# A change to a kernel

A Trainium2 kernel in raw Bass. Each change is traced through the code before it is run; then its result is given, and at the end why.

## The inputs

From the reference program:

~~~python
D_MODEL = 1024
BATCH = 1
SEQ = 512
DEPTH = 1
CHUNK = 64
D_MIX = D_MODEL
D_A = D_MIX // 2
D_B = D_MIX - D_A
H_A = 8
DH_A = D_A // H_A
H_B = 8
DH_B = D_B // H_B
SGU_BLOCK = 128
Q_BLOCK = 128
D_FF = 2816
N_SUB = 3
OFF_Z_A = 0
OFF_Q = 2 * D_A
OFF_K = OFF_Q + D_B
OFF_V = OFF_K + D_B
OFF_F = OFF_V + D_B
N_IN = OFF_F + H_B
EPS = 1e-6
NEG_INF = -1e30
_first_inputs = first_inputs
_narrow_inputs = first_inputs
D_MIX_2 = D_MODEL
D_RWKV = D_MIX_2 // 2
D_CONV = D_MIX_2 - D_RWKV
HEAD_SIZE = 64
N_HEADS = D_RWKV // HEAD_SIZE
LORA_W = 64
LORA_A = 64
LORA_G = 128
CONV_WIDTH = 31
D_SHIFT = 3 * D_RWKV + LORA_W + LORA_A + LORA_G
D_IN = D_SHIFT + 2 * D_CONV
RMS_EPS = 1e-6
GN_EPS = 64e-5
LN_EPS = 1e-5
DECAY_SCALE = math.exp(-0.5)
_first_inputs_2 = second_inputs
_narrow_inputs_2 = second_inputs
DEPTH_3 = 2
ROPE_THETA = 10000.0
A_HEADS = D_MODEL // 128
A_HEAD_DIM = 64
D_A_3 = A_HEADS * A_HEAD_DIM
IDX_HEADS = 8
IDX_DIM = 32
TOPK_MAX = 256
B_HEADS = D_MODEL // 256
def setup_inputs(seed=0):
    out = dict(first_inputs(seed))
    for name, value in second_inputs(seed + 1).items():
        if name != "x":
            out[name + "_2"] = value
    for name, value in third_inputs(seed + 2).items():
        if name != "x":
            out[name + "_3"] = value
    return out
def setup_inputs(seed=0):
    import zlib
    import numpy as np
    out = dict(_drawn_inputs(seed))
    spreads = {}
    factors = {'ffn1_norm_post_2': 2.754,
     'g_mix_3': 8.0,
     'lam_q1_3': 8.0,
     'lam_k1_3': 8.0,
     'lam_q2_3': 8.0,
     'lam_k2_3': 8.0,
     'g_subln_3': 25.296,
     'g_ffn_3': 8.0,
     'g_final_3': 8.881}
    for name, (base, spread) in spreads.items():
        noise = np.random.default_rng([zlib.crc32(name.encode()), seed]).standard_normal(out[name].shape)
        drawn = base * np.exp(spread * noise) if base else spread * noise
        out[name] = jnp.asarray(drawn.astype(out[name].dtype))
    for name, factor in factors.items():
        out[name] = (out[name] * factor).astype(out[name].dtype)
    return out
~~~

## The kernel

This version passes the check below. Parts that the changes do not touch are left out, as marked.

~~~python
from contextlib import ExitStack
import numpy as np
import concourse.bass as bass
from concourse import mybir
F32 = mybir.dt.float32
F32R = mybir.dt.float32r
BF16 = mybir.dt.bfloat16
ACT = mybir.ActivationFunctionType
ALU = mybir.AluOpType
AX = mybir.AxisListType.X
P = 128
S = 512
D = 1024
KD = D // P
# ... lines 15 to 25 left out
ORDER = [4, 5, 6, 7, 0, 1, 2, 3]
EPS = 1e-6
BIG = 1.0e30
# ... lines 29 to 33 left out
    def add(self, name, k=1):
        self.n[name] = self.n.get(name, 0) + k
        return self.n[name]
class Chain:
    def __init__(self, eng, sem):
        self.eng, self.sem, self.n = eng, sem, 0
    def __call__(self, ins):
        self.n += 1
        ins.then_inc(self.sem, 1)
        self.eng.wait_ge(self.sem, self.n)
    def mark(self, ins):
        self.n += 1
        ins.then_inc(self.sem, 1)
# ... lines 47 to 63 left out
def whole_plan():
    return dict(ada=True, final="g_final", subs=[
# ... lines 66 to 76 left out
def build_program(nc, T, plan):
# ... lines 78 to 81 left out
    with ctx:
# ... lines 83 to 86 left out
        A = sb("A", [P, KF, S])
# ... lines 88 to 93 left out
        ONES = sb("ONES", [P, P])
        PV = sb("PV", [P, T["pv"].shape[1]])
# ... lines 96 to 101 left out
        with nc.sbuf_tensor("HH", [P, KD, S], F32R) as HH, nc.sbuf_tensor("HL", [P, KD, S], F32R) as HL, \
# ... lines 103 to 105 left out
        Y, SQ = A[:, 0:KD, :], A[:, KD:2 * KD, :]
        PS = [ctx.enter_context(nc.psum_tensor(f"PS{b}", [P, S], F32)) for b in range(8)]
        cols, cn = T["cols"], T["cncols"]
        sems = {}
        def sem(name):
            if name not in sems:
                sems[name] = ctx.enter_context(nc.semaphore(name))
            return sems[name]
        def col(name, m, n=1):
            for what, at in (("shift", 0), ("pre", KD), ("post", 2 * KD)):
                if name.startswith(what) and name[len(what):].isdigit():
                    c = int(name[len(what):]) * 3 * KD + at + m
                    return CV[:, c:c + n]
            return PV[:, cols[name] + m:cols[name] + m + n]
        def const(name, n=P, rows=slice(0, P)):
            return CN[rows, cn[name]:cn[name] + n]
        EPS_COL = PV[:, cols["eps"]:cols["eps"] + 1]
        raw_loaded = [sem("raw_loaded0"), sem("raw_loaded1")]
# ... lines 124 to 130 stand in the diff
        sq_added = sem("sq_added")
        sq_done, stat_done, ln_done = sem("sq_done"), sem("stat_done"), sem("ln_done")
        r0_done, r_done = sem("r0_done"), sem("r_done")
        y_evac, x_done, t_ready = sem("y_evac"), sem("x_done"), sem("t_ready")
        hh_done, hl_done, out_done = sem("hh_done"), sem("hl_done"), sem("out_done")
        silu_done, act_ready = sem("silu_done"), sem("act_ready")
        gate_scaled, up_scaled = sem("gate_scaled"), sem("up_scaled")
        ah_done, al_done = sem("ah_done"), sem("al_done")
        stored = sem("stored")
        N_PARAMS = 2 * 16
        def ada_raw(a):
            n = a % ADA_SLOTS
# ... lines 143 to 148 stand in the diff
            else:
                n = a - ADA_FIRST
                eng.wait_ge(ada_loaded[n % ADA_SLOTS], 16 * (n // ADA_SLOTS + 1) + 16 // ADA_SLOTS * i)
        def out_wait(eng, t, sub, j):
            if sub["kind"] == "ffn":
                if j < KD - 1:
                    eng.wait_ge(out_done, t("out") + j + 1)
                else:
                    eng.wait_ge(w_used, t("w"))
            elif j % 2 == 0:
                eng.wait_ge(out_done, t("out") + j // 2 + 1)
            else:
                eng.wait_ge(w_used, t("w") - 3 + j // 2)
        def post_copies(s):
            return (4, 5, 6) if plan["ada"] and s == 0 else (4, 5)
        def deferred(s):
            return 0 < s < len(plan["subs"]) and plan["subs"][s]["kind"] == "ffn" and plan["subs"][s]["shift"] is None
# ... lines 166 to 179 left out
        IDB, MKC, MKB = (sb(n, [P, P], BF16) for n in ("IDB", "MKC", "MKB"))
# ... lines 181 to 207 left out
        def turn_plan(pairs, beside):
# ... lines 209 to 214 left out
            last = {n: max(x for x, y in enumerate(turns) if y[1] == n) for n in range(len(pairs))}
            return slots, turns, last
        def turn_bank(t, slots, key):
            return PS[TURN_BANKS[(t("slots") + slots.index(key)) % 2]]
        def pe_attention(pe, t, pairs, before_scores=lambda n: None, before_turns=lambda: None, beside={}, add=None,
# ... lines 220 to 226 left out
            def additions(pair, x, i):
                added = pair["added"](x, i)
                for a, (left, right, c0) in enumerate(added):
                    last = nc.tensor.matmul(score_bank(x, i)[:, c0:c0 + right.shape[-1]], left, right, start=False,
                                            stop=a == len(added) - 1)
# ... lines 232 to 255 left out
            def free_bank(key):
                s = slots.index(key)
# ... lines 258 to 262 left out
            def turn(n, k):
# ... lines 264 to 276 left out
                released.append((pt_evac, e0 + turns.index(("turn", n, k)) + 1))
            def attend(n):
# ... lines 279 to 286 left out
                for a, b in enumerate((0, 1, 3, 2)):
                    if b in needs:
                        pe.wait_ge(pt_evac, e0 + turns.index(("turn", n, needs[b])) + 1)
# ... lines 290 to 311 left out
        def act_attention(act, t, pairs, beside={}, between=lambda n: None, after_scores=lambda n: None):
            g0, e0 = t("pairs"), t("turns_done")
            slots, turns, last_turn = turn_plan(pairs, beside)
            def exps(n, part):
# ... lines 316 to 323 left out
                for i in PARTS[part]:
                    for x in range(2):
                        c = STAT_AT[i][x]
                        last = nc.scalar.activation(probs(pair, g, x, i), score_bank(x, i), ACT.Exp,
                                                    bias=ATT[:, g % 2, 1, c:c + 1], scale=pair["scale"],
                                                    accum_out=ATT[:, g % 2, 2, c:c + 1])
                last.then_inc(exp_done, 1)
            def copy_turned(n, k):
                if ("turn", n, k) not in slots:
                    return
                e = e0 + turns.index(("turn", n, k))
# ... lines 335 to 341 left out
                nc.scalar.activation(to, src, ACT.Copy).then_inc(pt_evac, 1)
# ... lines 343 to 355 left out
        def dve_attention(dve, t, pairs, chain, beside={}, between=lambda n: None, meanwhile=lambda n: None, weighed=lambda n: None):
            g0 = t("pairs")
            slots, turns, _ = turn_plan(pairs, beside)
            def maxima(n, part):
# ... lines 360 to 368 left out
                nc.vector.tensor_scalar(ATT[:, g % 2, 1, PART_STATS[part]], ATT[:, g % 2, 0, PART_STATS[part]], -pair["scale"],
# ... lines 370 to 418 left out
        def pe_token_unit(pe, t, h, w, u, banks, free=lambda i: None, order=range(NT)):
            h["unit_arrives"](w + u)
            wh, wl = (x[:, (w + u) % 2, :].rearrange("p (k c) -> p k c", k=4) for x in (WH, WL))
            for n, i in enumerate(order):
# ... lines 423 to 433 left out
        def act_token_blocks(act, t, used, evacuate, order=range(NT)):
            tokens = t.add("tokens", TOKEN_BLOCKS) - TOKEN_BLOCKS
            for n, i in enumerate(order):
# ... lines 437 to 454 left out
        def pairs_fox():
            def pair(m):
                def added(x, i):
# ... lines 458 to 460 left out
                return dict(two=True, q=lambda i: Q1[:, m, i * P:(i + 1) * P], k=lambda w: K1[:, m, 0:w], added=added, scale=1.0,
                            v=lambda x, k: VA1[:, k, (2 * m + x) * 64:(2 * m + x + 1) * 64], dest=YB1[:, m, :], minus=None, p=PB1)
            return [pair(m) for m in range(4)]
        def pool_mix1(pool):
            if plan["ada"]:
# ... lines 466 to 471 left out
        def pe_mix1(pe, t, sub, h):
# ... lines 473 to 510 left out
            def sums_before(n):
                if n == 0:
                    pe.wait_ge(r_done, t("norms"))
                if n == 3:
                    h["norm"](4, bank=PS[1], part=(0, 1))
            pe_attention(pe, t, pairs_fox(), before_attend=sums_before, after_first=lambda: h["norm"](4, bank=PS[BANK_O]))
            h["norm"](4, bank=PS[1], part=(2, 3))
            t.add("w", 11)
        def act_mix1(act, t, sub, h):
# ... lines 520 to 523 left out
            chain(nc.scalar.activation(F1, PS[0][0:8, :], ACT.Identity, bias=PV[0:8, cols["fox_b"]:cols["fox_b"] + 1]))
# ... lines 525 to 537 left out
            for n in (5, 6):
                done(n)
                for c in range(2):
                    m = 2 * (n - 5) + c
                    nc.scalar.activation(Q1[:, m, :], PS[(9 + m) % 8][:], ACT.Copy, scale=0.125).then_inc(proj_evac, 1)
                split(w + n + 2)
                if n == 5:
# ... lines 545 to 547 left out
                    nc.scalar.activation(ST1[:, :, 8], ST1[:, :, 8], ACT.Exp, scale=-0.5).then_inc(ln_r0, 1)
                    chain(nc.scalar.activation(F2, F2, ACT.Exp, scale=-1.0))
                    nc.scalar.activation(F2, F2, ACT.Ln, bias=1.0).then_inc(lf_done, 1)
            for n in (7, 8):
                done(n)
                for c in range(2):
                    m = 2 * (n - 7) + c
                    nc.scalar.activation(K1[:, m, :], PS[(13 + m) % 8][:], ACT.Copy).then_inc(proj_evac, 1)
# ... lines 556 to 558 left out
            for m in range(4):
                act.wait_ge(ya_ready, m + 1)
                nc.scalar.activation(SQ[:, m, :], YA1[:, m, :], ACT.Square).then_inc(sq_done, 1)
            act_token_blocks(act, t, w + 11, lambda i: nc.scalar.activation(
                VA1[:, i, :], PS[(17 + i) % 8][:], ACT.Copy).then_inc(proj_evac, 1), (3, 0, 1, 2))
            t.add("w", 11)
            split(w + 12)
            def square(m):
                act.wait_ge(pv_evac, m + 1)
                nc.scalar.activation(SQ[:, m, :], YB1[:, m, :], ACT.Square).then_inc(sq_done, 1)
# ... lines 569 to 658 left out
        SC_AT = {1: 0, 2: 256, 3: 640}
# ... lines 660 to 677 left out
        MARK = -3.0e38
# ... lines 679 to 688 left out
        DOTS_AFTER = {x: DOTS[3 * n:3 * n + 3] for n, x in enumerate(SLOTS3)}
# ... lines 690 to 693 left out
        def turns_of(u):
            return [(n, r) for n, r in enumerate(ROPED) if r[0] == u]
# ... lines 696 to 699 left out
        BANK3 = {key: 6 + n % 2 for n, key in enumerate(AUX3)}
# ... lines 701 to 706 left out
        def pair_diff(hd):
            return dict(two=False, q=lambda i: QB3[:, hd, i * P:(i + 1) * P], k=lambda w: KB3[:, hd, 0:w],
                        added=lambda x, i: [(IDB[:], MKB[:], i * P)], scale=0.125, v=lambda x, k: VB3[:, k, hd * P:(hd + 1) * P],
                        dest=OB3[:, hd, :], minus=LAM[:, 7:8], p=PB3, floor=FLOOR[:, :, hd])
        def pair_dsa(m):
            return dict(two=True, q=lambda i: QA3[:, m, i * P:(i + 1) * P], k=lambda w: KA3[:, m, 0:w],
                        added=lambda x, i: [(IDB[:], MK3[:, SC_AT[i]:SC_AT[i] + (i + 1) * P] if i else MKB[:], 0)],
                        scale=0.125, v=lambda x, k: VA3[:, k, (2 * m + x) * 64:(2 * m + x + 1) * 64],
# ... lines 715 to 720 left out
        def pool_mix3(pool, name):
# ... lines 722 to 728 left out
            for n, (_, c, size, to) in enumerate(ROPED):
# ... lines 730 to 736 left out
        def pe_mix3(pe, t, sub, h):
# ... lines 738 to 745 left out
            def aux(key):
                n = AUX3.index(key)
                if n >= 2:
                    kind, before = AUX3[n - 2]
                    if kind == "dots":
                        pe.wait_ge(dots_read, dots0 + DOTS.index(before) + 1)
# ... lines 752 to 786 left out
            nc.tensor.matmul(aux(("lambda", 0))[:, 0:2], ONES[:], LAM[:, 0:2], start=True, stop=True).then_inc(lam_sum, 1)
# ... lines 788 to 813 left out
            def sums_of_squares(bank, _):
                pe.wait_ge(sub_squared, t.add("sub", 4))
                for j in range(4):
                    nc.tensor.matmul(bank[32 * j:32 * j + 32, :], ONES[:, 0:32], SQ[:, j, :], start=True, stop=False)
# ... lines 818 to 836 left out
        def act_mix3(act, t, sub, h):
            w, split, turns0, dots0 = t("w"), h["split"], t("turns"), t("dots")
            def read_dots(u, c):
                for i, hd in DOTS_AFTER.get((u, c), []):
                    n = dots0 + DOTS.index((i, hd)) + 1
# ... lines 842 to 844 left out
                    nc.scalar.activation(SG[:, n % 2, 0:(i + 1) * P], PS[BANK3["dots", (i, hd)]][:, 0:(i + 1) * P],
                                         ACT.Relu, scale=float(32 ** -0.5)).then_inc(dots_read, 1)
            def token_blocks(u):
                act_token_blocks(act, t, w + u + 1, lambda i: nc.scalar.activation(
                    TOKENS3[u][0][:, i, :], PS[bank3(PROJ3[u][i])][:], ACT.Copy).then_inc(proj_evac, 1))
            for u in range(U3 - 1):
# ... lines 851 to 859 left out
                for c, j in enumerate(PROJ3[u]):
                    ps = PS[bank3(j)]
                    if u == 0 and c == 1:
                        ins = nc.scalar.activation(IW3, ps[0:8, :], ACT.Copy, scale=float(8 ** -0.5))
                    else:
                        n = [(r[0], r[1]) for r in ROPED].index((u, c))
                        if turns0 + n >= 3:
                            act.wait_ge(roped, turns0 + n - 2)
                        ins = nc.scalar.activation(TURN3[n % 3], ps[:], ACT.Copy)
                    ins.then_inc(proj_evac, 1)
# ... lines 870 to 872 left out
                if u == 1:
                    act.wait_ge(iw_turned, t.add("iw"))
                    nc.scalar.activation(W3[:].rearrange("p i h -> p (i h)"), PS[BANK3["weights", 0]][:, 0:8 * NT], ACT.Copy)\
# ... lines 876 to 880 left out
            def sub_square(j):
                act.wait_ge(pv_evac, g0 + j + 1)
                nc.scalar.activation(SQ[:, j, :], OB3[:, j, :], ACT.Square).then_inc(sub_squared, 1)
# ... lines 884 to 886 left out
            def last_block(i):
                nc.scalar.activation(VB3[:, i, :], PS[bank3(PROJ3[13][i])][:], ACT.Copy).then_inc(proj_evac, 1)
            def beside_scores(n):
# ... lines 890 to 892 left out
                if n == 7:
                    act.wait_ge(sub_read, t.add("sub_read"))
                    h["chain"](nc.scalar.activation(R0[:], V[:], ACT.Ln))
                    nc.scalar.activation(R0[:], R0[:], ACT.Exp, scale=-0.5).then_inc(sub_r0, 1)
# ... lines 897 to 918 left out
        def dve_mix3(dve, t, sub, h):
# ... lines 920 to 922 left out
            lam = cols[f"lam{layer}"]
            nc.vector.tensor_tensor(LAM[:, 0:2], PV[:, lam:lam + 2], PV[:, lam + 2:lam + 4], ALU.mult).then_inc(lam_in, 1)
# ... lines 925 to 936 left out
            def weigh(i, hd):
                n = dots0 + DOTS.index((i, hd)) + 1
                dve.wait_ge(dots_read, n)
                relu, weight = SG[:, n % 2, 0:(i + 1) * P], W3[:, i, hd:hd + 1]
                if hd == 0:
                    ins = nc.vector.tensor_scalar(scores(i), relu, weight, None, ALU.mult)
                else:
                    ins = nc.vector.scalar_tensor_tensor(scores(i), relu, weight, scores(i), ALU.mult, ALU.add)
                ins.then_inc(weighed, 1)
# ... lines 946 to 948 left out
            def take(i, n):
                chain(nc.vector.max(M8[:], scores(i)))
                chain(nc.vector.match_replace(scores(i), M8[:], scores(i), MARK))
                if n == TOPK // 8 - 1:
                    ins = nc.vector.tensor_scalar(MK3[:, SC_AT[i]:SC_AT[i] + (i + 1) * P], scores(i), MARK / 2, -BIG,
                                                  ALU.is_gt, ALU.mult)
                    if i == 3:
                        ins.then_inc(keys_taken, 1)
# ... lines 957 to 1048 left out
        act_steps = [("low rank",)] + [("sig d", m) for m in range(4)] + [("sig a", m) for m in range(4)] \
            + [("kk raw",), ("kk sq",), ("kk r0",), ("t2",), ("rkb",), ("inverse",), ("decays",)] + [("bonus", m) for m in range(4)]
        dve_steps = [("cols",)] + [("sums", m) for m in range(4)] + [("kk v",), ("kk root",), ("k2",), ("rk",), ("kk",)] \
# ... lines 1052 to 1105 left out
        step_at = {e: {k: n + 1 for n, k in enumerate(x)} for e, x in (("pe", pe_steps), ("act", act_steps), ("dve", dve_steps))}
        def stepper(eng, name):
            order = {"pe": pe_steps, "act": act_steps, "dve": dve_steps}[name]
            at = [0]
            def raise_(ins, *key, landed=True):
                assert order[at[0]] == key, (order[at[0]], key)
                at[0] += 1
                ins.then_inc(step_sem[name], 1)
# ... lines 1114 to 1143 left out
        def pe_mix2(pe, t, sub, h):
# ... lines 1145 to 1148 left out
            for u in range(U2):
# ... lines 1150 to 1164 left out
                elif u == 7:
                    after("act", "kk sq")
# ... lines 1167 to 1198 left out
        def pe_pairs(pe, raise_, after):
            mm = nc.tensor.matmul
            def products(m, a):
# ... lines 1202 to 1210 left out
                for b in range(2):
                    for n in range(NT):
                        for c, to in enumerate(CHUNK_ROWS):
                            tk = slice(n * P + c * CH, n * P + (c + 1) * CH)
                            for par, ro in enumerate(CHUNK_ROWS):
# ... lines 1216 to 1257 left out
            def read_queries(m):
# ... lines 1259 to 1263 left out
                for n in range(NT):
                    for par, to in enumerate(CHUNK_ROWS):
                        for c, rows in enumerate(CHUNK_ROWS):
                            last = mm(tile(fill(c)[to, :], n), tz(par, n, 0, rows), au(m, par, 2, n, rows), start=True, stop=True)
                raise_(last, "r", m)
            def local_values(m):
                for n in range(NT):
                    for part in range(2):
                        for par, to in enumerate(CHUNK_ROWS):
                            for c, rows in enumerate(CHUNK_ROWS):
# ... lines 1274 to 1276 left out
            def merges(m):
                after("act", "yl", m)
                for n in range(NT):
                    for x in range(3):
                        for par, to in enumerate(CHUNK_ROWS):
                            for c, rows in enumerate(CHUNK_ROWS):
# ... lines 1283 to 1368 left out
            for m in range(4):
                last = mm(PS[6][:], ONES[:], C2[:, m, :], start=m == 0, stop=m == 3)
# ... lines 1371 to 1378 left out
            for m in range(4):
                last = mm(PS[6][:], ONES[:], SQC2[:, m, :], start=m == 0, stop=m == 3)
# ... lines 1381 to 1398 left out
        def act_mix2(act, t, sub, h):
# ... lines 1400 to 1403 left out
            def evacuate(u):
                for c in range(2):
                    q = 2 * (u - 4) + c
                    ac(chunk_of(q), PS[unit_banks(u)[c]][:], ACT.Copy, scale=OM2[:, mu_of(q):mu_of(q) + 1]).then_inc(proj_evac, 1)
            for u in range(U2):
# ... lines 1409 to 1416 left out
                if u == 4:
                    after("dve", "cols")
# ... lines 1419 to 1427 left out
                elif u == 6:
# ... lines 1429 to 1432 left out
                    for m in range(4):
                        act.wait_ge(shifted, 3 + m)
                        last = ac(KK2[:, m, :], K2[:, m, :], ACT.Copy, scale=col("k_k", m))
                    raise_(last, "kk raw")
# ... lines 1437 to 1439 left out
                    raise_(last, "kk sq")
                elif u == 7:
                    after("dve", "kk v")
                    h["chain"](ac(R0[:], R[:], ACT.Ln))
                    raise_(ac(R0[:], R0[:], ACT.Exp, scale=-0.5), "kk r0", landed=False)
                    after("pe", "kk")
                    for m in range(4):
                        last = ac(TMP2[m], B2[:, m, :], ACT.Identity, scale=col("k_a", m), bias=OM2[:, 14 + m:15 + m])
                    raise_(last, "t2", landed=False)
                    for m in range(4):
                        last = ac(RKB2[:, m * P:(m + 1) * P], const("blocks"), ACT.Copy, scale=col("r_k", m))
                    raise_(last, "rkb", landed=False)
                    raise_(ac(INV2, DEC2, ACT.Exp, scale=DECAY), "inverse")
                    raise_(ac(DEC2, DEC2, ACT.Exp, scale=-DECAY), "decays", landed=False)
                elif u == 9:
                    for m in range(4):
                        after("pe", "bonus", m)
                        raise_(ac(BV2[m], PS[BONUS_BANK[m]][:], ACT.Copy), "bonus", m, landed=False)
            split(w + U2 + 1)
            t.add("w", U2)
            def take(to, src, *key):
                raise_(ac(to, src, ACT.Copy), *key, landed=False)
            def chunks(x, c):
                return x.rearrange("p (n c t) -> p n c t", c=2, t=CH)[:, :, c, :]
            def local_values(m):
                after("dve", "r", m)
                for c in range(2):
                    last = ac(chunks(V2[:, m, :], c), fill(c)[:, 4 * CH:8 * CH].rearrange("p (n t) -> p n t", t=CH), ACT.Copy)
                raise_(last, "yl", m, landed=False)
            def merges(m):
                after("pe", "mg", m)
                for c, dest in enumerate((B2, KK2)):
                    last = ac(dest[:, m, :], fill(c)[:], ACT.Copy)
# ... lines 1473 to 1495 left out
            def root(key):
# ... lines 1497 to 1499 left out
                raise_(ac(r0, r0, ACT.Exp, scale=-0.5), "root", key)
# ... lines 1501 to 1517 left out
        def dve_mix2(dve, t, sub, h):
# ... lines 1519 to 1523 left out
            raise_(v.tensor_scalar(OM2[:, 0:14], col("mu", 0, 14), -1.0, 1.0, ALU.mult, ALU.add), "cols")
# ... lines 1525 to 1562 left out
            for u in range(U2):
# ... lines 1564 to 1582 left out
                elif u == 8:
# ... lines 1584 to 1587 left out
                    after("act", "kk raw")
# ... lines 1589 to 1752 left out
        def pool_mixers(pool):
            for n, sub in enumerate(s for s in plan["subs"] if s["kind"] != "ffn"):
# ... lines 1755 to 1764 left out
        for sub_ in plan["subs"]:
            starts[sub_["name"]] = (n_sub_w, n_sub_hl + KD)
            n_sub_w += sum(c for _, c in sub_["units"])
# ... lines 1768 to 1771 left out
        def _(sp):
            sp.dma_start(PV[:], T["pv"]).then_inc(params, 16)
            sp.dma_start(ONES[:], T["ones"]).then_inc(params, 16)
            if plan["ada"]:
                for a in range(ADA_FIRST):
                    sp.dma_start(ada_raw(a), T["ada"][a]).then_inc(first_loaded[a], 16)
# ... lines 1778 to 1800 left out
        def _(pool):
            if plan["ada"]:
                def load_ada(a, i=0):
                    pool.wait_ge(ada_used, a - ADA_SLOTS + 1 + i)
                    src = T["ada"][bass.ds(a + i, 1), :, :].rearrange("o p n -> (o p) n")
# ... lines 1806 to 1812 left out
        def _(pe):
# ... lines 1814 to 1834 left out
                    last.then_inc(w_used, 1)
                    return
                for c in range(2):
                    for k in range(KD):
                        last = block(c, k)
                    if c == 1:
                        last.then_inc(w_used, 1)
                    between(c)
            def norm(n=KD, src=None, order=None, weights=None, bank=None, part=None):
                e = t("norms") if part and part[0] else t.add("norms")
                src = SQ if src is None else src
                bank = PS[4 + e % 2] if bank is None else bank
                for j in part or range(n):
                    pe.wait_ge(sq_done, t.add("sq"))
                    if j == 0 and e >= 2:
                        pe.wait_ge(r_done, e - 1)
                    m = order[j] if order else j
                    last = nc.tensor.matmul(bank[:], ONES[:] if weights is None else weights,
# ... lines 1853 to 1858 stand in the diff
                pe.wait_ge(sq_added, t.add("added"))
                nc.tensor.matmul(PS[4 + e % 2][:], ONES[:], SQ[:, ORDER[0], :], start=True, stop=False)
                pe.wait_ge(sq_done, t("sq"))
                nc.tensor.matmul(PS[4 + e % 2][:], ONES[:], SQ[:, ORDER[-1], :], start=False, stop=True).then_inc(stat_done, 1)
            def rest_added():
                e = t("norms")
                pe.wait_ge(sq_added, t.add("added"))
                nc.tensor.matmul(PS[4 + e % 2][:], ONES[:], SQ[:, 4, :], start=False, stop=False)
                pe.wait_ge(sq_done, t.add("sq", 4))
                nc.tensor.matmul(PS[4 + e % 2][:], ONES[:], SQ[:, 7, :], start=False, stop=True).then_inc(stat_done, 1)
            def keep_clock(n):
                for _ in range(n):
                    nc.tensor.matmul(PS[4 + (t("norms") + 1) % 2][:], ONES[:], CN[:, 0:S], start=True, stop=True)
            def ada(a, i=0):
                raw = ada_unit(a)
                for c in range(2):
                    out = PS[6][:, bass.ds(2 * a + c + 2 * i, 1)]
                    if a < ADA_FIRST and c == 0:
                        ada_arrives(pe, a)
                        for k in range(KD):
                            nc.tensor.matmul(out, raw[:, c, k, :], PV[:, cols["silu_c"] + k:cols["silu_c"] + k + 1],
                                             start=k == 0, stop=k == KD - 1)
                    else:
                        if a < ADA_FIRST or c == 0:
                            pe.wait_ge(ada_summed, a + 1 + i)
                        last = nc.tensor.matmul(out, raw[:, c, 0, :], ONES[:, 0:1], start=True, stop=True)
                last.then_inc(ada_used, 1)
            def entry(w, s):
# ... lines 1887 to 1890 left out
                for n, k in enumerate(entry_order(s)):
# ... lines 1892 to 1897 left out
                    if post and n == 3:
                        norm(part=range(4))
# ... lines 1900 to 1903 left out
            def ffn(sub, s):
                w, base = t("w"), t("act_ready")
                with_ada = plan["ada"] and s == 0
                def gate_up(u, i=0):
# ... lines 1908 to 1911 left out
                    if with_ada and 2 <= u < KF - 4:
                        ada(ADA_FIRST + u - 2, i)
                    elif with_ada and u >= KF - 4:
                        for a in ADA_LATE[u - KF + 4]:
                            ada(a - 2)
# ... lines 1917 to 1929 left out
                def down(u, i=0):
# ... lines 1931 to 1934 left out
                    for m in ORDER:
                        if u == 0 and m == 0:
                            pe.wait_ge(act_ready, t("act_ready"))
                        if u == 0 and m == 6 and with_ada:
                            for a in range(ADA - ADA_SLOTS - 2, ADA - ADA_SLOTS):
                                ada(a)
# ... lines 1941 to 1956 left out
            def out_projection(order):
                w = t("w")
                t.add("hl", KD)
                for u in range(4):
# ... lines 1961 to 1963 left out
                    if u == 0:
                        pairs.sort(key=lambda x: order.index(x[1]))
                    for c, k in pairs:
                        m = ORDER[2 * u + c]
                        if u == 0 and c == 0:
                            pe.wait_ge(hl_done, t("hl") - KD + order.index(k) + 1)
# ... lines 1970 to 1973 left out
                t.add("w", 4)
            def ada_columns(a):
                raw, out = ada_unit(a), PS[6][:, 2 * a:2 * a + 1]
                ada_arrives(pe, a)
                for k in range(KD):
                    nc.tensor.matmul(out, raw[:, 0, k, :], PV[:, cols["silu_c"] + k:cols["silu_c"] + k + 1],
                                     start=k == 0, stop=k == KD - 1)
            def ada_summed_columns(a):
                pe.wait_ge(ada_summed, a + 1)
                nc.tensor.matmul(PS[6][:, 2 * a + 1:2 * a + 2], ada_unit(a)[:, 1, 0, :], ONES[:, 0:1], start=True, stop=True)\
                    .then_inc(ada_used, 1)
            pe.wait_ge(params, N_PARAMS)
            if plan["ada"]:
                for _ in range(16):
                    nc.tensor.matmul(PS[7][:, 0:P], ONES[:], ONES[:], start=True, stop=True)
                pe.wait_ge(sc_ready, 1)
                ada_columns(0)
# ... lines 1991 to 2003 stand in the diff
                if sub["kind"] == "ffn":
                    ffn(sub, s)
                    if s == 0:
                        pe.wait_ge(consts_ready, 4)
                else:
                    pe_mixers[sub["kind"]](pe, t, sub, dict(mm3=mm3, blocks=blocks, unit_arrives=unit_arrives,
                                                           project=project, norm=norm, keep_clock=keep_clock))
                    out_projection(K_ORDER.get(sub["kind"], list(range(KD))))
                if sub["post"]:
                    norm_added()
                    keep_clock(8 if deferred(s + 1) else 6)
                    t.add("y_evac", len(post_copies(s)))
                if plan["ada"] and s == 0:
                    pe.wait_ge(y_evac, t("y_evac"))
                    pe.wait_ge(sq_done, t("sq"))
                    for a in range(ADA - ADA_SLOTS, ADA):
                        ada(a)
                if deferred(s + 1):
                    continue
                if plan["final"] or s + 1 < len(plan["subs"]):
                    norm() if sub["post"] else norm_added()
                    if s + 1 < len(plan["subs"]):
                        keep_clock(3)
                        pe.wait_ge(r_done, t("norms"))
                        keep_clock(2)
        @block.scalar
        def _(act):
            t = Tally()
            chain = Chain(act, sem("act_chain"))
            def split(w, i=0):
                if w >= n_w:
                    return
                act.wait_ge(raw_loaded[w % 2], 16 * (w // 2 + 1) + 8 * i)
                if w >= 2:
                    act.wait_ge(w_used, w - 1 + i)
                nc.scalar.activation(WH[:, w % 2, :], RAW[:, w % 2, :], ACT.Copy).then_inc(w_hi, 1)
            def rsqrt(n=KD, bank=None):
                e = t.add("norms")
                act.wait_ge(stat_done, e)
                if e > 1:
                    act.wait_ge(r_done, e - 1)
# ... lines 2045 to 2050 stand in the diff
                for j, m in enumerate(order):
                    if t("x"):
                        act.wait_ge(x_done, t("x") - KD + j + 1)
                    nc.scalar.activation(SQ[:, m, :], X[:, m, :], ACT.Square).then_inc(sq_done, 1)
                following()
                rsqrt()
            def enter(s):
                act.wait_ge(stat_done, t("norms"))
                for n, m in enumerate(entry_order(s)):
                    act.wait_ge(x_done, t("x") - KD + n + 1)
                    nc.scalar.activation(halves(s)[0][:, m, :], X[:, m, :], ACT.Copy, scale=col(plan["subs"][s]["pre"], m)).then_inc(hh_done, 1)
                    nc.scalar.activation(SQ[:, m, :], X[:, m, :], ACT.Square).then_inc(sq_done, 1)
                if not plan["subs"][s - 1]["post"]:
                    split(t("w") + 1)
                rsqrt()
            def high(src, shift=None, given=0, ready=lambda m: None, order=range(KD), part=range(KD)):
                if part[0] == 0:
                    t.add("t", KD - given)
                for m in (order[x] for x in part):
# ... lines 2070 to 2072 left out
                    if shift:
                        ins = nc.scalar.activation(HH[:, m, :], src[:, m, :], ACT.Identity, bias=col(shift, m))
                    else:
                        ins = nc.scalar.activation(HH[:, m, :], src[:, m, :], ACT.Copy)
                    ins.then_inc(hh_done, 1)
            def ffn(sub, s):
# ... lines 2079 to 2088 left out
                def high_act(n, i=0):
                    nc.scalar.activation(AH[:, n % 2, :, :], A[:, bass.ds(2 * n + 2 * i, 2), :], ACT.Copy)\
# ... lines 2091 to 2103 left out
                    split(w + u + 2)
                w = t.add("w", KF)
                t.add("act_ready", KF)
                act.wait_ge(act_ready, t("act_ready"))
                def after_down(u, i=0):
                    act.wait_ge(w_used, w + u + 1 + i)
                    high_act(u + 2, i)
                    split(w + u + 2, i)
                with act.Fori(0, DOWN - 3, 2) as i:
                    after_down(0, i)
                    after_down(1, i)
                after_down(DOWN - 3)
                act.wait_ge(w_used, w + DOWN - 1)
                split(w + DOWN)
                t.add("w", DOWN)
            act.wait_ge(params, N_PARAMS)
            if plan["ada"]:
                sc = PV[:, cols["silu_c"]:cols["silu_c"] + KD]
# ... lines 2122 to 2128 stand in the diff
                if not deferred(s):
                    high(Y, sub["shift"])
                if sub["kind"] == "ffn":
                    ffn(sub, s)
                else:
                    act_mixers[sub["kind"]](act, t, sub, dict(split=split, rsqrt=rsqrt, chain=chain, high=high))
                    w = t("w")
                    for u in range(3):
                        act.wait_ge(w_used, w + u + 1)
                        split(w + u + 2)
                    t.add("w", 4)
                nc.scalar.preload_act_table_set("natural_log_exp_and_others")
                if sub["post"]:
                    act.wait_ge(stat_done, t("norms"))
                    for j, m in enumerate(ORDER):
                        out_wait(act, t, sub, j)
                        nc.scalar.activation(SQ[:, m, :], PS[m][:], ACT.Square).then_inc(sq_done, 1)
# ... lines 2146 to 2148 left out
                if plan["final"] or s + 1 < len(plan["subs"]):
                    if sub["post"]:
                        split(t("w") + 1)
                        enter(s + 1) if deferred(s + 1) else norm_in(range(KD))
                    else:
                        if deferred(s + 1):
                            enter(s + 1)
                        else:
                            norm_in(ORDER, lambda: split(t("w") + 1))
        @block.vector
        def _(dve):
# ... lines 2160 to 2167 left out
            def rsqrt(n=KD, bank=None):
                e = t.add("norms")
# ... lines 2170 to 2176 left out
            def low(src, shift=None, order=range(KD)):
                def one(m):
                    dve.wait_ge(hh_done, hh0 + list(order).index(m) + 1)
# ... lines 2180 to 2193 left out
            def norm_in(gain, shift, summed=False):
                if not summed:
                    rsqrt()
                lo = low(Y, shift) if gain != plan["final"] else None
                for m in range(KD):
                    nc.vector.scalar_tensor_tensor(Y[:, m, :], X[:, m, :], col(gain, m), R[:], ALU.mult, ALU.mult)\
                        .then_inc(t_ready, 1)
                    if lo and m >= 1:
                        lo(m - 1)
                if lo:
                    lo(KD - 1)
            def ffn(sub, s):
                w, base = t("w"), t("silu")
                scaled = t.add("scaled", KF) - KF if deferred(s) else 0
                def scale(u, i=0):
# ... lines 2209 to 2225 left out
                with_ada = plan["ada"] and s == 0
                def step(u, i=0):
                    if deferred(s):
                        scale(u, i)
# ... lines 2230 to 2234 left out
                    if with_ada and u < KF - 4:
                        ada_sums(ADA_FIRST + u, i)
                    elif with_ada:
                        for a in ADA_LATE[u - KF + 4]:
                            ada_sums(a)
# ... lines 2240 to 2258 left out
                if with_ada:
                    for u in range(DOWN - 3):
                        after_down(u)
                        if u < ADA_SLOTS:
                            ada_sums(ADA - ADA_SLOTS + u)
                else:
                    with dve.Fori(0, DOWN - 3, 2) as i:
                        after_down(0, i)
                        after_down(1, i)
                after_down(DOWN - 3)
                split(w + DOWN)
                t.add("w", DOWN)
                t.add("ah", DOWN)
            def add_squares(j):
                if j < 1:
                    return
                dve.wait_ge(sq_done, t("sq") + j + 1)
                first = SQ[:, ORDER[0], :]
                ins = nc.vector.tensor_tensor(first, first, SQ[:, ORDER[j], :], ALU.add)
                if j < KD - 2:
# ... lines 2279 to 2285 stand in the diff
                if a < ADA_FIRST:
                    x, by = raw[:, 1, :, :], silu_c.to_broadcast([P, KD, P])
                else:
# ... lines 2289 to 2295 stand in the diff
                bank = PS[6][:, a:b]
                nc.vector.tensor_tensor(CV[:, a:b], bank, PV[:, cols["b_ada"] + a:cols["b_ada"] + b], ALU.add)\
                    .then_inc(cv_read, 1)
                dve.wait_ge(cv_read, t.add("cv"))
                for v in range(a // KD, -(-b // KD)):
                    c0, c1 = max(a, v * KD), min(b, (v + 1) * KD)
                    sub, what, m = v // 3, v % 3, c0 - v * KD
                    if what == 0:
                        continue
                    name, factor = ("npre", 1.0) if what == 1 else ("npost", 0.5 if sub != 1 else 1.0)
                    g = PV[:, cols[f"{name}{sub}"] + m:cols[f"{name}{sub}"] + m + c1 - c0]
                    cv = CV[:, c0:c1]
                    chain(nc.vector.scalar_tensor_tensor(cv, cv, 1.0, g, ALU.add, ALU.mult))
                    if factor != 1.0:
                        chain(nc.vector.tensor_scalar(cv, cv, factor, None, ALU.mult))
            dve.wait_ge(params, N_PARAMS)
            t.add("sq", KD)
# ... lines 2313 to 2319 stand in the diff
                dve.wait_ge(ada_used, ADA_FIRST)
                modulation(0, 2 * ADA_FIRST)
            norm_in(plan["subs"][0]["pre"], plan["subs"][0]["shift"], summed=True)
            dve.wait_ge(cn_loaded, 16)
            for to, name in ((IDB, "ident"), (MKC, "causal"), (MKB, "chunked")):
                nc.vector.tensor_copy(to[:], const(name)).then_inc(consts_ready, 1)
            nc.vector.tensor_copy(PICK[:], const("pick", 8)).then_inc(consts_ready, 1)
            half = PV[:, cols["ffn1_post_half"]:cols["ffn1_post_half"] + 2 * KD]
            chain(nc.vector.tensor_scalar(half, half, 0.5, None, ALU.mult))
            split(1)
            for s, sub in enumerate(plan["subs"]):
                if sub["kind"] == "ffn":
                    ffn(sub, s)
                else:
                    dve_mixers[sub["kind"]](dve, t, sub, dict(split=split, rsqrt=rsqrt, chain=chain, low=low))
                    w = t("w")
                    for u in range(3):
                        split(w + u + 2)
                    t.add("w", 4)
                t.add("x", KD)
                t.add("sq", KD if sub["kind"] == "mix1" else 0)
                more = plan["final"] or s + 1 < len(plan["subs"])
                if sub["post"]:
                    copied = post_copies(s)
                    for j, m in enumerate(ORDER[:-1]):
                        dve.wait_ge(sq_done, t("sq") + j + 1)
# ... lines 2346 to 2348 left out
                    t.add("sq", KD)
# ... lines 2350 to 2368 left out
                    if lo:
                        lo(KD - 1)
                        split(t("w") + 1)
                        dve.wait_ge(sq_done, t("sq") + 7)
                        chain(nc.vector.tensor_tensor(SQ[:, 4, :], SQ[:, 4, :], SQ[:, 5, :], ALU.add))
                        nc.vector.tensor_tensor(SQ[:, 4, :], SQ[:, 4, :], SQ[:, 6, :], ALU.add).then_inc(sq_added, 1)
                    t.add("sq", KD)
                else:
                    lo = enter(s + 1) if deferred(s + 1) else None
                    for j, m in enumerate(ORDER):
# ... lines 2379 to 2388 left out
                    if more:
                        t.add("sq", KD)
                out_passed(t, sub)
                dve.wait_ge(x_done, t("x"))
                if plan["ada"] and s == 0:
                    dve.wait_ge(ada_used, ADA)
                    modulation(2 * (ADA - ADA_SLOTS), VECTORS * KD)
                if s + 1 < len(plan["subs"]):
# ... lines 2397 to 2400 left out
                    norm_in(plan["subs"][s + 1]["pre"], plan["subs"][s + 1]["shift"])
                elif plan["final"]:
                    norm_in(plan["final"], None)
# ... lines 2404 to 2513 left out
def vectors(a):
    v = {"eps": np.full(P, EPS, np.float32), "c": a["c"][0], "silu_c": np.zeros(D, np.float32), "b_ada": a["b_ada"][0]}
# ... lines 2516 to 2530 left out
def laid_out(a, plan):
    v = vectors(a)
    cols, at = {}, 0
    for name, x in v.items():
        cols[name] = at
# ... lines 2536 to 2547 left out
    if plan["ada"]:
        arrays["ada"] = np.ascontiguousarray(channel_units(a["w_ada"][0]))
    arrays.update(more_arrays(a, plan))
    return arrays, cols, cncols
def launch_parts(a, plan, nc):
    arrays, cols, cncols = laid_out(a, plan)
    T = {n: nc.dram_tensor("in_" + n, x.shape, mybir.dt.from_np(x.dtype), kind="ExternalInput").ap()
         for n, x in arrays.items()}
    T["out"] = nc.dram_tensor("out_x", (D, S), F32, kind="ExternalOutput").ap()
    kinds = [s["kind"] for s in plan["subs"]]
    n = len(kinds)
    T["cols"], T["cncols"] = cols, cncols
    whole = sum(k == "mix1" or k != "ffn" or sub["shift"] is not None for k, sub in zip(kinds, plan["subs"]))
# ... lines 2561 to 2571 left out
~~~

## The check

Each version is built for the chip and then run in the instruction-level simulator with its race detector on. The run must end, and the outputs must be finite and agree with the reference within bounds. A version can fail by a data race, a semaphore race, a deadlock, NaN or inf, wrong values, a read of memory that it has not written, or a refusal by the build. The simulator fills memory that was never written with NaN and refuses most reads of bytes that still belong to an earlier tile. The race detector takes semaphore waits and drains, with what follows from them, as order. Queue order serves between TensorE's matmuls and transposes, except in the row-tile case below; on another engine it does not order a compute instruction's write after an earlier compute instruction's read, whatever the distance. It also counts as data races, when nothing orders them, two engines on one PSUM bank and 32-partition quadrant, reads included; two matmuls from different row tiles of one tiling mode into one bank and quadrant; and two Pool instructions in which different Q7 cores both read or both write the same 16 partitions, the cores being counted from each operand's start partition. A wait on an engine's compute instruction covers its earlier compute instructions. Most reads of SBUF or PSUM bytes last written under another tensor's name are refused, padding included.

## Change 1, to the kernel above

~~~diff
--- before.py
+++ after.py
@@ -124,7 +124,8 @@
         ada_loaded = [sem(f"ada_loaded{n}") for n in range(ADA_SLOTS)]
         first_loaded = [sem(f"first_loaded{n}") for n in range(ADA_FIRST)]
         x_loaded, cn_loaded = sem("x_loaded"), sem("cn_loaded")
-        ada_scaled, ada_summed = sem("ada_scaled"), sem("ada_summed")
+        ada_scaled, ada_summed, ada_scaled_act, ada_halved_act = (
+            sem(n) for n in ("ada_scaled", "ada_summed", "ada_scaled_act", "ada_halved_act"))
         w_hi, w_lo, w_used = sem("w_hi"), sem("w_lo"), sem("w_used")
         ada_used, cv_read, cv_ready, sc_ready = sem("ada_used"), sem("cv_read"), sem("cv_ready"), sem("sc_ready")
         params = sem("params")
@@ -143,6 +144,7 @@
             return (G if ADA_FIRST > a >= ADA_SLOTS else E)[:, 4 * n:4 * n + 4, :].rearrange("p a b -> p (a b)")
         def ada_unit(a):
             return ada_raw(a).rearrange("p (o k c) -> p o k c", o=2, c=P)
+        ADA_BY_ACT = (3, 4, 5)
         def ada_arrives(eng, a, i=0):
             if a < ADA_FIRST:
                 eng.wait_ge(first_loaded[a], 16)
@@ -1853,6 +1855,13 @@
                                             src[:, m, :], start=j == 0, stop=j == n - 1)
                 if j == n - 1:
                     last.then_inc(stat_done, 1)
+            def input_norm():
+                e = t.add("norms")
+                t.add("sq", KD)
+                pe.wait_ge(sq_added, t.add("added"))
+                for j in range(2):
+                    last = nc.tensor.matmul(PS[4 + e % 2][:], ONES[:], SQ[:, j, :], start=j == 0, stop=j == 1)
+                last.then_inc(stat_done, 1)
             def norm_added():
                 e = t.add("norms")
                 t.add("sq", KD)
@@ -1991,13 +2000,15 @@
                 ada_columns(1)
                 ada_summed_columns(0)
                 ada_summed_columns(1)
-            norm()
-            if plan["ada"]:
                 for a in range(2, ADA_FIRST):
                     ada_columns(a)
                     if a > 2:
                         ada_summed_columns(a - 1)
+                    if a == 3:
+                        input_norm()
                 ada_summed_columns(ADA_FIRST - 1)
+            else:
+                input_norm()
             for s, sub in enumerate(plan["subs"]):
                 if plan["ada"] and s == 0:
                     pe.wait_ge(cv_read, 1)
@@ -2045,6 +2056,14 @@
                 nc.scalar.activation(R0[:], (PS[4 + e % 2] if bank is None else bank)[:], ACT.Ln, bias=EPS_COL, scale=1.0 / (n * P)).then_inc(ln_done, 1)
                 act.wait_ge(ln_done, e)
                 nc.scalar.activation(R0[:], R0[:], ACT.Exp, scale=-0.5).then_inc(r0_done, 1)
+            def ada_products(n, a):
+                raw = ada_unit(a)
+                ada_arrives(act, a)
+                act.wait_ge(sc_ready, 1)
+                for k in range(KD):
+                    c = cols["silu_c"] + k
+                    ins = nc.scalar.activation(raw[:, 1, k, :], raw[:, 1, k, :], ACT.Copy, scale=PV[:, c:c + 1])
+                ins.then_inc(ada_scaled_act, 1)
             def norm_in(order, following=lambda: None):
                 if t("norms"):
                     act.wait_ge(stat_done, t("norms"))
@@ -2122,7 +2141,7 @@
                 nc.scalar.activation(sc, PV[:, cols["c"]:cols["c"] + KD], ACT.Silu).then_inc(sc_ready, 1)
             nc.scalar.preload_act_table_set("natural_log_exp_and_others")
             act.wait_ge(x_loaded, 16)
-            norm_in(range(KD))
+            norm_in(range(KD), lambda: [ada_products(n, a) for n, a in enumerate(ADA_BY_ACT) if plan["ada"]])
             split(0)
             split(1)
             for s, sub in enumerate(plan["subs"]):
@@ -2279,7 +2298,20 @@
                     chain(ins)
                 else:
                     ins.then_inc(sq_added, 1)
+            def input_squares():
+                dve.wait_ge(sq_done, KD)
+                chain(nc.vector.tensor_tensor(SQ[:, 0:4, :], SQ[:, 0:4, :], SQ[:, 4:8, :], ALU.add))
+                nc.vector.tensor_tensor(SQ[:, 0:2, :], SQ[:, 0:2, :], SQ[:, 2:4, :], ALU.add).then_inc(sq_added, 1)
+            def ada_sums_of_act(a):
+                x, n = ada_unit(a)[:, 1, :, :], ADA_BY_ACT.index(a)
+                dve.wait_ge(ada_scaled_act, n + 1)
+                nc.vector.tensor_tensor(x[:, 0:4, :], x[:, 0:4, :], x[:, 4:8, :], ALU.add).then_inc(ada_halved_act, 1)
+                dve.wait_ge(ada_halved_act, 2 * n + 1)
+                nc.vector.tensor_tensor(x[:, 0:2, :], x[:, 0:2, :], x[:, 2:4, :], ALU.add).then_inc(ada_halved_act, 1)
+                dve.wait_ge(ada_halved_act, 2 * n + 2)
+                nc.vector.tensor_tensor(x[:, 0:1, :], x[:, 0:1, :], x[:, 1:2, :], ALU.add).then_inc(ada_summed, 1)
             def ada_sums(a, i=0):
+                before = 3 * (a - sum(x < a for x in ADA_BY_ACT))
                 raw = ada_unit(a)
                 silu_c = PV[:, cols["silu_c"]:cols["silu_c"] + KD].unsqueeze(2)
                 ada_arrives(dve, a, i)
@@ -2289,7 +2321,7 @@
                     x, by = raw, silu_c.unsqueeze(1).to_broadcast([P, 2, KD, P])
                 nc.vector.tensor_tensor(x, x, by, ALU.mult).then_inc(ada_scaled, 1)
                 for n, half in enumerate((4, 2, 1)):
-                    dve.wait_ge(ada_scaled, 3 * a + n + 1 + 3 * i)
+                    dve.wait_ge(ada_scaled, before + n + 1 + 3 * i)
                     nc.vector.tensor_tensor(x[..., 0:half, :], x[..., 0:half, :], x[..., half:2 * half, :], ALU.add)\
                         .then_inc(ada_summed if half == 1 else ada_scaled, 1)
             def modulation(a, b):
@@ -2313,7 +2345,14 @@
             if plan["ada"]:
                 dve.wait_ge(sc_ready, 1)
                 for a in range(ADA_FIRST):
-                    ada_sums(a)
+                    if a == 3:
+                        input_squares()
+                    if a in ADA_BY_ACT:
+                        ada_sums_of_act(a)
+                    else:
+                        ada_sums(a)
+            else:
+                input_squares()
             rsqrt()
             split(0)
             if plan["ada"]:
~~~

### Trace

1. The hunks in order:
   - Hunk 1 adds two semaphores, `ada_scaled_act` and `ada_halved_act`.
   - Hunk 2 adds `ADA_BY_ACT = (3, 4, 5)`.
   - Hunk 3 adds PE `input_norm`: bank `PS[4 + e % 2]`, reads `SQ[:, 0:2]`, waits `sq_added`, raises `stat_done`.
   - Hunk 4 moves the first PE norm from after units 0 and 1 to after `ada_columns(3)` and `ada_summed_columns(2)`.
   - Hunk 5 adds ACT `ada_products`: in place on `raw[:, 1, k, :]`, raises `ada_scaled_act`.
   - Hunk 6 calls it as `following` in the first ACT `norm_in`.
   - Hunk 7 adds DVE `input_squares` and `ada_sums_of_act`, and `before` in `ada_sums`.
   - Hunk 8 puts `before` into the `ada_scaled` wait.
   - Hunk 9 reorders the first DVE loop.

2. Are units 3, 4 and 5 all below `ADA_FIRST`? The constant is left out. However, `modulation(0, 2 * ADA_FIRST)` precedes the first DVE `norm_in`, which needs shift and pre of sub 0, that is CV columns 0 to 15. So `ADA_FIRST` is at least 8, and `ada_arrives` takes the branch `eng.wait_ge(first_loaded[a], 16)`.

3. ACT inputs. `ada_products` waits `first_loaded[a]` and `sc_ready` 1, the latter raised by the Silu that writes the `silu_c` columns of PV. The scale is a [P,1] fp32 column in SBUF, a per-partition pointer that the Trainium skill (ScalarE: Activation LUTs) allows as scale. Copy is among the cheap functions that the same page puts in every table set. Each of the 8 instructions covers its own k, so none reads another's output. Only the last raises the semaphore, and a wait on it covers the earlier seven.

4. Does PE read bytes that ACT rewrites? `ada_columns(a)` reads `raw[:, 0, k, :]`, while ACT and DVE write `raw[:, 1, ...]`. PE reads `[:, 1, 0, :]` only in `ada_summed_columns(a)`, after `ada_summed >= a + 1`. The halves are disjoint.

5. `ada_sums_of_act` counts. For a=3, n=0: wait `ada_scaled_act` 1; the half-4 add raises `ada_halved_act` to 1, wait 1; the half-2 add raises it to 2, wait 2; the last add raises `ada_summed`. For a=4: wait 2, then 3 and 4. For a=5: wait 3, then 5 and 6. Every dependent DVE pair has a completion wait between. DVE takes no direct wait on the load, but ACT's wait on `first_loaded` precedes its increment, so the order follows.

6. `ada_summed` order on DVE: units 0, 1, 2 from `ada_sums`, 3, 4, 5 from the new function, then 6 onward. Each raises it once, in unit order, so `a + 1` keeps its meaning on PE.

7. `ada_scaled` counts. One `ada_sums` raises it three times: the product, half 4 and half 2. Unit 2 has `before` 6, waits 7, 8, 9, and ends at 9. Unit 6 has `before = 3 * (6 - 3) = 9`; its product raises to 10 and the first wait is 10. Unit 7 waits 13, 14, 15. In ffn, `ADA_FIRST + u` is a Python value beyond 5, so the subtraction stays 3, and `3 * i` still carries the loop register. No stale wait arises.

8. Input squares. ACT writes SQ chunks 0 to 7, raising `sq_done` to 8. DVE waits `KD` = 8. The first add gives s0+s4, s1+s5, s2+s6, s3+s7 in chunks 0 to 3, and `chain` waits on it. The second gives chunk 0 = s0+s2+s4+s6 and chunk 1 = s1+s3+s5+s7. PE multiplies ONES by both with start at j=0 and stop at j=1, so the result is the total of all eight. ACT still divides by `n * P` with n=8. The values are right. SQ already feeds matmuls after DVE writes in `add_squares` and `norm_added`, so the operand types are already in use in that form.

9. Banks: e=1 on PE selects PS[5]; ACT's e=1 selects PS[5] and waits `stat_done` 1. The ada columns go to PS[6] and the warm-up to PS[7]. Moving the norm among the ada matmuls shares no accumulation bank, so `first_mm` clears nothing foreign.

10. Tallies. Removed `norm()` added 1 to norms and 8 to sq; `input_norm` adds 1 and `KD`. DVE keeps its printed `t.add("sq", KD)`. For `sq_added`, DVE raises 1 in `input_squares` and PE takes `t.add("added")` = 1. The later `norm_added` waits 2, met only by the seventh `add_squares` step. `rest_added` also goes by the tally. The shift is uniform in the printed users; fully left-out users cannot be traced.

11. Deadlock question. DVE: sums 0 to 2, then `sq_done` 8, then unit 3 waits ACT's products. ACT: squares, products 3 to 5, then `rsqrt` waits `stat_done`. PE: columns 0 to 3, summed 0 to 2, then `sq_added` 1. ACT's products need only loads and `sc_ready`, so they finish before its wait on PE. `sq_added` needs only ACT's squares and DVE sums 0 to 2. PE then raises `stat_done` and goes on. After its loop DVE enters `rsqrt`, fed by ACT. No cycle exists. Without ada, the `else` branches pair `input_norm` with `input_squares`, and the lambda's list is empty.

12. Reuse of slots. A later load into unit 3's slot waits `ada_used` through `a - ADA_SLOTS + 1`. PE's increments come in unit order, each after `ada_summed`, thus after DVE and after ACT's products. G is later reused by ffn; ACT gets there only after the DVE norm, which follows `dve.wait_ge(ada_used, ADA_FIRST)`. That closes ACT's own read-then-write too.

13. Reuse of SQ and A. DVE's reads end before `sq_added`, then PE's matmuls, `stat_done`, and ACT's later work. DVE's own writes to Y touch A chunks 0 to 7, not SQ. Could E or G overlap SQ? Their base lines are left out, but the original already loaded all first units and summed them on DVE with no order against ACT's squares, so an overlap would have raced in the passing version.

14. Legality and space: the new DVE operands are fp32-sized SBUF views with matching shapes [P,4,S], [P,2,S], [P,4,128], [P,2,128] and [P,1,128], all starting at partition 0, so no quadrant mismatch. No buffer is added, only two semaphores.

15. Weighing: no fault was found. The riskiest new access is ACT's in-place product on the DMA-loaded units, with DVE halving after it. It is closed by `ada_arrives(act, a)` before and `dve.wait_ge(ada_scaled_act, n + 1)` after. The remaining risk is a left-out user of `sq_added` or `ada_scaled` with an absolute count. The forecast is a pass.

Verdict before the run: it passes the check (chance of passing: 90 in 100).

### Result

The version passed the check.

## Why change 1 passed

A near version failed with a data race:

~~~text
RaceCondition: Single-core race (core 0)
READ(PV) without proper synchronization with prior op WRITE(PV) which is Activation instruction #1, but this READ is only synchronized with Activation instructions through #0.
Prior Instruction I-12741 : ACT Activation wait:S[params]>=32 out=[dt.float32@PV_set+9:[[422, 128], [1, 8]]] in=[dt.float32@PV_set+1:[[422, 128], [1, 8]], 0, 1, 0] func=ActivationFunctionType.Silu  update:S[sc_ready]++1
Current Instruction I-12753 : ACT Activation wait:S[first_loaded3]>=16 out=[dt.float32@E_set+7168:[[8192, 128], [1, 128]]] in=[dt.float32@E_set+7168:[[8192, 128], [1, 128]], 0, dt.float32@PV_set+9:[[422, 128], [1, 1]], 0] func=ActivationFunctionType.Copy 
~~~

From that version to this one:

~~~diff
--- before.py
+++ after.py
@@ -2060,4 +2060,5 @@
                 raw = ada_unit(a)
                 ada_arrives(act, a)
+                act.wait_ge(sc_ready, 1)
                 for k in range(KD):
                     c = cols["silu_c"] + k
~~~

The riskiest spot is `ada_products` on ScalarE. Its eight Copy activations take `scale=PV[:, c:c + 1]`, and the `silu_c` columns of PV are written on the same engine by the Silu activation that ends in `.then_inc(sc_ready, 1)`.

`act.wait_ge(sc_ready, 1)` before the loop makes the reads follow that write. The near version differs only by lacking this line. Its message names I-12741, the Silu writing eight columns from `PV_set+9`, and I-12753, a Copy whose scale operand is `PV_set+9`. The Copy waited only for `first_loaded3`, so it was "only synchronized with Activation instructions through #0".

The deciding rule comes from the message: a later read on ScalarE needs a wait that covers the earlier write, or an explicit drain, and queue order does not serve. The Trainium skill (VectorE: DVE Perf Modes) supports it: an adjacent same-engine read after write was read stale, a ScalarE accumulator output used as the next op's `scale` included. Here the squares stand between the pair; whether a chip would read stale there is not run.

Elsewhere, `dve.wait_ge(ada_scaled_act, n + 1)` orders DVE's halving after the products, and `pe.wait_ge(sq_added, t.add("added"))` orders `input_norm` after the folded squares.

The trace in hindsight. The forecast was right. Step 3 decided it: it named the `sc_ready` wait and the Silu that raises it, though without saying why a wait is needed when both instructions are on ScalarE. Step 15 ranked the in-place products as the riskiest access, while the near run failed on the PV scale operand.

The recount agrees: `before` is 6 for unit 2, 9 for unit 6 and 12 for unit 7, and `ada_halved_act` ends at 2, 4 and 6.

Steps 2, 10, 12 and 13 leaned on left-out lines: the value of `ADA_FIRST`, unseen users of `sq_added`, ACT's path to the reuse of G, and the bases of E and G. Step 13 also argued from the earlier version's pass. The pass leaves no fault visible there in the simulator.

To carry over. When work that reads a per-partition `scale` column moves onto the ScalarE queue that also wrote the column, check for a wait on the writer's semaphore before the first read; under this checker queue order does not replace it.
